# A change to a kernel

A Trainium2 kernel in raw Bass. Each change is traced through the code before it is run; then its result is given, and at the end why.

## The inputs

From the reference program:

~~~python
D_MODEL = 1024
BATCH = 1
SEQ = 256
DEPTH = 2
HG_HEADS = 4
HG_DK = 128
HG_DV = 128
HG_F = HG_HEADS * HG_DK
HG_V = HG_HEADS * HG_DV
HG_CHUNK = 64
SB_HEADS = 8
SB_DH = 64
SB_W = SB_HEADS * SB_DH
SB_BLOCK = 128
PEER_HEADS = 8
PEER_NKEYS = 128
PEER_N = PEER_NKEYS * PEER_NKEYS
PEER_DKEY = 128
PEER_TOPK = 16
PEER_TOK_BLOCK = 16
DN_ALPHA = (2.0 * DEPTH) ** 0.25
DN_BETA = (8.0 * DEPTH) ** -0.25
LN_EPS = 1e-5
RMS_EPS = 1e-6
IN_SIZES = (HG_F, HG_F, HG_V, HG_V, SB_W, SB_W, SB_W, D_MODEL, D_MODEL)
IN_WIDTH = sum(IN_SIZES)
IN_SPLITS = tuple(int(s) for s in np.cumsum(IN_SIZES)[:-1])
GRID_W = 64
CTX_LEN = 256
N_MIXERS = 2
N_HEADS = 16
N_KV_HEADS = 4
HEAD_DIM = D_MODEL // N_HEADS
GROUP = N_HEADS // N_KV_HEADS
Q_DIM = N_HEADS * HEAD_DIM
KV_DIM = N_KV_HEADS * HEAD_DIM
WINDOW = 128
BLOCK = 128
ROPE_THETA = 10000.0
ROPE_QUARTER = HEAD_DIM // 4
CONV_WIDTH = 3
D_FF = 2816
N_MOD = 9
NEG_INF = -1e30
HALF_STEP = 0.5
_drawn_inputs = setup_inputs
def setup_inputs(seed=0):
    out = dict(first_inputs(seed))
    for name, value in second_inputs(seed + 1).items():
        if name != "x":
            out[name + "_2"] = value
    return out
def setup_inputs(seed=0):
    import zlib
    import numpy as np
    out = dict(_drawn_inputs(seed))
    spreads = {}
    factors = {'b_ada': 4.563, 'lb_logits': 8.0, 'hg_norm_g': 32.316, 'attn_sink_2': 8.0}
    for name, (base, spread) in spreads.items():
        noise = np.random.default_rng([zlib.crc32(name.encode()), seed]).standard_normal(out[name].shape)
        drawn = base * np.exp(spread * noise) if base else spread * noise
        out[name] = jnp.asarray(drawn.astype(out[name].dtype))
    for name, factor in factors.items():
        out[name] = (out[name] * factor).astype(out[name].dtype)
    return out
~~~

## The kernel

This version passes the check below. Parts that the changes do not touch are left out, as marked.

~~~python
import math
from contextlib import ExitStack
import numpy as np
import concourse.bass as bass
from concourse import mybir
F32 = mybir.dt.float32
U32 = mybir.dt.uint32
F32R = mybir.dt.float32r
ALU = mybir.AluOpType
ACT = mybir.ActivationFunctionType
AX_X = mybir.AxisListType.X
P = 128
D = 1024
KC = D // P
SEQ = 256
TT = SEQ // P
DEPTH = 2
# ... lines 18 to 21 left out
SB_HEADS = 8
SB_DH = 64
PEER_HEADS = 8
TOPK = 16
# ... lines 26 to 28 left out
D_FF = 2816
FC = D_FF // P
# ... lines 31 to 36 left out
ADA_FIRST = 4
BESIDE_MIXERS = (12, 10)
MOD_BESIDE = 2
LEVELS = (64, 32, 16, 8, 4, 2, 1)
STRIP = 32
# ... lines 42 to 44 left out
V_BMOD = 0
# ... lines 46 to 51 left out
        self.sem = sem
        self.base = 0
    def at(self, k):
        return self.base + k
class Steps:
    def __init__(self, eng, count):
        self.eng, self.count, self.n = eng, count, count.base
    def tick(self, ins):
        ins.then_inc(self.count.sem, 1)
        self.n += 1
        self.count.base = self.n
    def wait(self):
        self.eng.wait_ge(self.count.sem, self.n)
    def link(self, ins):
        self.tick(ins)
        self.wait()
    def loop(self, turns, per_turn, body):
        start = self.n
        with self.eng.Fori(0, turns) as i:
            self.n = start + i * per_turn
            body(i)
        self.n = self.count.base = start + turns * per_turn
# ... lines 74 to 97 left out
        self.name, self.n, self.each, self.cols, self.last = name, n, chunks, cols, last
        self.source, self.split, self.first, self.index = source, split, first, index
# ... lines 100 to 112 left out
        self.order, self.landed_before, self.tiles = order, landed_before, 0
# ... lines 114 to 116 left out
        self.raw, self.hi, self.lo, self.whole = raw, hi, lo, whole
# ... lines 118 to 124 left out
        self.issued = 0
    def add(self, name, n, chunks, cols, source, split=True, last=None, deep=False):
        first = len(self.order)
# ... lines 128 to 152 left out
    def group(self, after=0):
        at = self.now + after
        return self.groups[at] if 0 <= at < len(self.groups) else None
    def split_before(self, g):
        return sum(o.n for o in self.groups if o.split and o.first < g.first)
    def whole_before(self, g):
        return sum(o.n for o in self.groups if not o.split and o.first < g.first)
# ... lines 160 to 171 left out
        at = g.starts(t, 2 * half)
        cols = slice((c0 - at) * g.cols, (c1 - at) * g.cols)
# ... lines 174 to 216 left out
        self.issued = 2
# ... lines 218 to 228 left out
        before = self.groups[self.groups.index(g) - 1]
# ... lines 230 to 249 left out
    def sections(self, pe, t, j, turn):
        g = self.group()
        slot, landed = g.place(t, j, turn)
        if g.split:
            for k in range(QUARTERS):
                pe.wait_ge(self.lo_made.sem, t * QUARTERS + (g.index * QUARTERS + k + 1))
                yield g.starts(t, k), g.chunks(t)[k], [
                    slots[:, k, 0:g.chunks(t)[k] * g.cols].rearrange("p (c n) -> p c n", n=g.cols)
                    for slots in (self.hi, self.lo)]
        else:
            for half in range(2):
                pe.wait_ge(self.landed[2 * slot + half], landed * 32 + 32)
                c0, c1 = g.starts(t, 2 * half), g.starts(t, 2 * half + 2)
                yield c0, c1 - c0, [self.part(g, t, slot, half, c0, c1)
                                    .rearrange("p (c n) -> p c n", n=g.cols)]
    def section_done(self, mm):
        mm.then_inc(self.used.sem if self.group().split else self.whole_used.sem, 1)
def columns(w, cols):
    if isinstance(cols, range):
        first, step = cols.start // 512, cols.step // 512
# ... lines 270 to 277 left out
DOWN_TILES = 6
def down_tiles(w):
    def source(t, c0, c1):
        unit, at = 2 * t + c0 // 4, c0 % 4
# ... lines 282 to 287 left out
def _build(nc, ctx, a, out):
    def sb(name, shape, dt=F32):
        return ctx.enter_context(nc.sbuf_tensor(name, shape, dt))
    def signal(name):
        return Signal(ctx.enter_context(nc.semaphore(name)))
    raw = sb("raw", [P, 4, 2 * QUARTER])
    split_base = nc.sbuf_base
    w_hi = sb("w_hi", [P, QUARTERS, QUARTER], F32R)
    w_lo = sb("w_lo", [P, QUARTERS, QUARTER], F32R)
    w_whole = nc.alloc_sbuf_tensor_at("w_whole", [P, 4, 2 * QUARTER], F32, offset=split_base)
# ... lines 298 to 305 stand in the diff
    ident = columns_in[:, 4 * P:5 * P]
    iota16 = columns_in[:, 5 * P:5 * P + TOPK]
    strip_sum = columns_in[:, 5 * P + TOPK:COLUMNS]
    tri = sb("tri", [P, P])
    before = sb("before", [P, P])
    before_neg = sb("before_neg", [P, P])
# ... lines 312 to 322 left out
    rows = sb("rows", [P, 3, D])
    context_kT = sb("context_kT", [P, 4, SEQ])
    context_v = sb("context_v", [P, TT, NKV * HD])
    ps = ctx.enter_context(nc.psum_tensor("ps", [P, 4, 1024], F32))
# ... lines 327 to 330 left out
    def begin_parts(name, size, dt=F32R, side_size=0):
# ... lines 332 to 334 left out
        if side_size:
            side = inner.enter_context(nc.sbuf_tensor(f"side_{name}", [P, side_size], F32))
        parts = None
        if size:
            parts = inner.enter_context(nc.sbuf_tensor(f"parts_{name}", [P, size], dt))
    def begin_stretch(name, arena_size, parts_size, side_size=0):
        nonlocal arena
        inner.close()
        outer.close()
        arena = outer.enter_context(nc.sbuf_tensor(f"arena_{name}", [P, arena_size], F32))
        begin_parts(name, parts_size, F32R, side_size)
    def carve(*shapes, of=None):
        whole = arena if of is None else of
        at, out_ = 0, []
        for shape in shapes:
            n = math.prod(shape)
            v = whole[:, at:at + n]
            if len(shape) > 1:
                names = [f"d{i}" for i in range(len(shape))]
                v = v.rearrange(f"p ({' '.join(names)}) -> p {' '.join(names)}",
                                **{m: s for m, s in zip(names[1:], shape[1:])})
            out_.append(v)
            at += n
        assert at <= whole.shape[1], (at, whole.shape)
        return out_
# ... lines 360 to 363 left out
    unit_free = [signal(f"unit_free_{u}") for u in range(2)]
    vec_step = signal("vec_step")
    act_step = signal("act_step")
# ... lines 367 to 373 left out
    act_ready = signal("act_ready")
# ... lines 375 to 381 left out
    GR = 8
    row_landed = [signal(f"rows_landed_{s}") for s in range(GR)]
    row_used = signal("row_used")
    turned = signal("turned")
# ... lines 386 to 389 left out
    sb_lost = signal("stick_losses_made")
    sb_summed = signal("stick_losses_summed")
    sb_left = signal("stick_rest_made")
    sb_weighed = signal("stick_weights_made")
    sb_valued = signal("stick_values_summed")
    sb_kept = signal("stick_values_kept")
# ... lines 396 to 406 left out
    summed = signal("summed")
# ... lines 408 to 433 left out
    x_normed = signal("x_normed")
# ... lines 435 to 440 stand in the diff
    context_gate_kept = signal("context_gate_row_kept")
# ... lines 442 to 445 left out
    weights = WeightStream(raw, w_hi, w_lo, w_whole, halves_landed, hi_made, lo_made, used, whole_used)
# ... lines 447 to 449 left out
    def modulation_tiles(*ranges):
        each = [(w_, t) for w_, t0, t1 in ranges for t in range(t0, t1)]
# ... lines 452 to 454 left out
    def add_block_1(l):
# ... lines 456 to 465 left out
        up = [w("w_up_a", l), w("w_up_b", l)]
# ... lines 467 to 483 left out
        at = MOD_BESIDE * l
# ... lines 485 to 535 left out
    with nc.Block(no_gpsimd_drain=True) as block:
# ... lines 537 to 541 left out
        def _(dve):
            dve.wait_ge(act_step.sem, act_step.base)
# ... lines 544 to 546 left out
    def unit_wait(eng, j, turn):
        eng.wait_ge(unit_free[j].sem, turn + unit_free[j].at(1))
# ... lines 549 to 561 left out
    def project_features(pe, t, bank, x_parts, j=None, turn=None, arrive=None):
        g = weights.group()
        last = sum(g.each) - 1
        if j is None:
            j, turn = t % 2, t // 2
        for start, n, parts in weights.sections(pe, t, j, turn):
            if arrive is not None:
                arrive(pe, start // 2)
            for b in range(g.cols // P):
                for c in range(n):
                    row = start + c
                    mm = product(pe, bank(b), [x[:, row, :] for x in x_parts],
# ... lines 574 to 579 stand in the diff
                for c in range(n):
                    group, row = divmod(8 * t + start + c, FC)
                    mm = product(pe, ps[:, unit + group, m * 512:(m + 1) * 512],
                                 [x[:, row, m * P:(m + 1) * P] for x in x_parts],
                                 [w_[:, c, :] for w_ in parts], False, row == 0, row == FC - 1)
            weights.section_done(mm)
    def project_by_token(pe, t, place, x_parts, first):
        g = weights.group()
        last = sum(g.each) - 1
        for m in range(TT):
            for start, n, parts in weights.sections(pe, t, t % 2, t // 2):
                for c in range(n):
                    row = start + c
# ... lines 593 to 598 left out
    def project_tokens(pe, t, place, x_parts, arrive=None):
        g = weights.group()
        last = sum(g.each) - 1
        for start, n, parts in weights.sections(pe, t, t % 2, t // 2):
            if arrive is not None:
                arrive(pe, start // 2)
            for m in range(TT):
                for c in range(n):
                    row = start + c
# ... lines 608 to 612 left out
    def blocks_of(unit):
        return lambda b: ps[:, unit, b * SEQ:(b + 1) * SEQ]
# ... lines 615 to 636 left out
        dst, bias = adacol[:, l, :], vcol[:, 0, V_BADA + 48 * l:V_BADA + 48 * (l + 1)]
        row = arena[:, 0:1024].rearrange("k (u n) -> k u n", u=2)
# ... lines 639 to 732 left out
            def arrive(pe, pair):
                pe.wait_ge(pair_split.sem, split_base + pair + 1)
# ... lines 735 to 791 left out
    def input_projection(block, l, qa, sg, km, ia, ga, qb, kb, vb, B, cleared, beside_columns, arrive):
# ... lines 793 to 828 left out
        def _(dve):
# ... lines 830 to 840 left out
            for t in range(n):
# ... lines 842 to 859 left out
                if t == 5:
                    dve.wait_ge(act_ready.sem, act_ready.at(1))
                    g = ga.rearrange("p t n -> p (t n)")
                    dve.tensor_tensor(g, ps[:, t % 2, :], g, ALU.mult) \
                       .then_inc(unit_free[t % 2].sem, 1)
                else:
                    dst = flat.get(t, tokens.get(t)).rearrange("p h t -> p (h t)")
                    dve.tensor_copy(dst, ps[:, t % 2, :]).then_inc(unit_free[t % 2].sem, 1)
# ... lines 868 to 872 left out
    class StickBreaking:
        GROUPS = SB_HEADS // 2
        WIDTH = SEQ + P
        def __init__(self, qb, kb, vb, obT, Y, L, S):
            self.qb, self.kb, self.vb, self.obT = qb, kb, vb, obT
# ... lines 878 to 886 stand in the diff
                    at = slice(64 * n, 64 * n + 64)
                    mm = pe.matmul(self.bank[n][:, cols], self.kb[at, g, keys], self.qb[at, g, queries],
                                   start=True, stop=True)
            mm.then_inc(sb_scored.sem, 1)
        def sums(self, pe, g):
            pe.wait_ge(sb_lost.sem, sb_lost.at(g + 1))
            for n in range(2):
                u, L = self.bank[n], self.L
                pe.matmul(u[:, 0:SEQ], tri[:], L[:, n, 0:SEQ], start=True, stop=False)
                pe.matmul(u[:, P:SEQ], ones[:], L[:, n, SEQ:], start=False, stop=True)
                mm = pe.matmul(u[:, SEQ:], tri[:], L[:, n, SEQ:], start=True, stop=True)
# ... lines 898 to 917 stand in the diff
            act.wait_ge(sb_left.sem, sb_left.at(g + 1))
            act.activation(self.S, self.S, ACT.Exp).then_inc(sb_weighed.sem, 1)
        def losses(self, dve, v, g):
            L = self.L
# ... lines 922 to 948 stand in the diff
        def keep_gate(act, t):
# ... lines 950 to 957 stand in the diff
            def _(sp):
# ... lines 959 to 979 stand in the diff
                    for b in range(blocks):
                        mm = pe.matmul(ps[:, (n + 1) % 2, b * P:(b + 1) * P],
# ... lines 982 to 997 stand in the diff
                        b = h * TT + t
                        dst = ps[:, 1, t * 512 + h * P:t * 512 + (h + 1) * P]
                        mm = pe.matmul(dst, scores[:, b * P:(b + 1) * P], ia[:, t, h * P:(h + 1) * P],
# ... lines 1001 to 1006 left out
            def between(pe, pair):
                if pair == 2:
                    pe.wait_ge(vec_ready.sem, vec_ready.at(4 + NL))
                    for h in range(HG_HEADS):
                        for t in range(TT):
                            mm = pe.transpose(ps[:, 0, h * SEQ + t * P:h * SEQ + (t + 1) * P],
# ... lines 1013 to 1026 stand in the diff
                act.activation(stat[:, 8:16], stat[:, 0:8], ACT.Sqrt).then_inc(act_ready.sem, 1)
                beside.keep_rows(act)
            @block.vector
            def _(dve):
# ... lines 1031 to 1033 left out
                def take(n):
                    dve.wait_ge(pe_done.sem, pe_done.at(n + 1))
                    mask = level_mask[:, n, :].unsqueeze(1).to_broadcast([P, blocks, P])
# ... lines 1037 to 1039 left out
                for n, m in enumerate(LEVELS):
                    nb = 1024 // (2 * m)
                    def halves(ap):
                        r = ap.rearrange("p (b two m) -> p b two m", two=2, m=m)
                        return r[:, :, 0, :], r[:, :, 1, :]
                    b_lo, b_hi = halves(B)
                    e_lo, e_hi = halves(E)
                    mid = b_lo[:, :, m - 1:m].to_broadcast([P, nb, m])
# ... lines 1048 to 1058 stand in the diff
                        dve.wait_ge(pe_done.sem, pe_done.at(n + 1))
                    v.link(dve.tensor_tensor(halves(qe)[1], halves(q_all)[1], e_hi, ALU.mult))
                    dve.tensor_tensor(halves(ke)[0], halves(k_all)[0], e_lo, ALU.mult) \
                       .then_inc(vec_ready.sem, 1)
                    dve.wait_ge(vec_ready.sem, vec_ready.at(1 + n))
                    if n % 2:
                        stick.rest(dve, v, n // 2)
                tiles = [ap.rearrange("p (h t m) -> p h t m", t=TT, m=P) for ap in (B, E, qe, ke, q_all, k_all)]
                tb, te, tq, tk, tqa, tka = tiles
# ... lines 1068 to 1075 stand in the diff
                dve.tensor_tensor(tk[:, :, 0, :], tka[:, :, 0, :], te[:, :, 0, :], ALU.mult) \
                   .then_inc(vec_ready.sem, 1)
                take(NL)
                stick.rest(dve, v, NL // 2)
                dve.wait_ge(pe_done.sem, pe_done.at(NL + 2))
                dve.tensor_copy(cross[:], ps[:, 0, 0:512]).then_inc(vec_ready.sem, 1)
                dve.wait_ge(pe_done.sem, pe_done.at(NL + 3))
# ... lines 1083 to 1091 left out
                dve.wait_ge(act_ready.sem, act_ready.at(2 + NL))
# ... lines 1093 to 1098 left out
                dve.wait_ge(pe_done.sem, pe_done.at(4 + NL))
# ... lines 1100 to 1357 left out
        def arrive(pe, pair):
            pe.wait_ge(pair_split.sem, split_base + pair + 1)
        return arrive
    def ln_cols(at, group, l, k):
        first = at + (2 * l + k) * KC
        return vcol[:, group, first:first + KC]
    def peer_queries(block, l, hf_tok, pqT, keys, keysT, sc, arrive):
# ... lines 1365 to 1398 left out
        def _(act):
# ... lines 1400 to 1409 left out
            act.copy(rows[:, 1, :], ps[:, 3, :]).then_inc(act_ready.sem, 1)
            act.wait_ge(pe_done.sem, pe_done.at(3))
            act.copy(keysT.rearrange("p h n -> p (h n)"), ps[:, 2, :]).then_inc(act_ready.sem, 1)
# ... lines 1413 to 1431 left out
    class SideModulation:
        HOME = STRIP - 3
        def __init__(self, conditions, targets):
            self.conditions, self.targets = conditions, targets
# ... lines 1436 to 1442 stand in the diff
            v.tick(dve.tensor_copy(self.wide[:, :, self.HOME:self.HOME + self.conditions],
                                   cond[:, :, 0:self.conditions]))
        def halves(self, pe, first, last):
            for n in range(first, min(last, 2 * self.tiles)):
                t, half = n // 2, n % 2
                if half == 0:
                    self.sections = weights.sections(pe, t, t % 2, t // 2)
                start, chunks, (part,) = next(self.sections)
                at = self.HOME - self.conditions * t
                mm = strip_products(pe, 3, start, part, chunks, self.wide[:, :, at:at + STRIP], t == 0)
                weights.section_done(mm)
        def keep_rows(self, act):
            product_wait(act, self.tiles - 1)
            act.copy(self.row, ps[:, 3, 0:512]).then_inc(mod_rows.sem, 1)
# ... lines 1457 to 1534 left out
        tiles, mod_tensor, mod_scalar = modulation_programs(
            l, rows[:, 0, :].rearrange("k (u n) -> k u n", u=2))
# ... lines 1537 to 1649 left out
    HEADS = 2 * TT * PEER_HEADS
    EXPERT_UNIT = 2
    SHARE = 2
    SHARED = TOPK // SHARE
# ... lines 1654 to 1714 left out
        def use(self, dve, head, first, last, turn=0):
# ... lines 1716 to 1807 left out
    def fetching(block, experts, heads, rows_ahead=0):
# ... lines 1809 to 1815 left out
    def close_layer(block, l, experts):
        last = l == DEPTH - 1
        first, heads = experts.done, HEADS - experts.done
        late = max(first, HEADS - PEER_HEADS)
        looped = late - first
        assert looped % 2 == 0
        normed = y_tok
# ... lines 1823 to 1829 stand in the diff
            at = c // 2 % 2 * 512 + c % 2 * P
            return ps[:, later_units[c // 4], at:at + P]
        summed_at, normed_at, turned_at, split_at = (24, 26, 28, 29) if last else (27, 28, 29, 30)
        if last:
            scale, shift = mod_cols(0, 1, 0), lambda c: modcol[:, 0, c, 0:1]
        else:
            scale, shift = adacol[:, 1, 8:16], lambda c: bcol[:, c:c + 1]
# ... lines 1837 to 1841 left out
        def _(pe):
# ... lines 1843 to 1849 left out
            for q in range(late, HEADS):
                experts.shared_rows(pe, q, 0, (q - late) % 2,
                                    q == max(experts.helped, HEADS - PEER_HEADS))
                if q == turned_at:
# ... lines 1854 to 1856 left out
                    mm.then_inc(turned.sem, 1)
# ... lines 1858 to 2077 left out
        def arrive(pe, pair):
            pe.wait_ge(pair_split.sem, split_base + pair + 1)
        return arrive
    def gate_up(name, h, hff, silu, experts, heads):
        weights.begin(f"gu_{name}")
        with nc.Block(no_gpsimd_drain=True) as block:
# ... lines 2084 to 2088 left out
            def _(pe):
                def tile(t, j, turn):
                    unit_wait(pe, j % 2, turn * 2 + j // 2)
# ... lines 2092 to 2094 left out
            def _(act):
                def tile(t, j, turn):
                    split_ahead(act=act, tile=(t, j, turn))
                    product_wait(act, t)
                    unit_wait(act, j, turn)
# ... lines 2100 to 2103 left out
            def _(dve):
                def tile(t, j, turn):
# ... lines 2106 to 2109 left out
                    dve.tensor_tensor(hff[0][:, bass.ds(t * 512, 512)], silu[:, j, :],
                                      ps[:, j, 512:1024], ALU.mult).then_inc(unit_free[j].sem, 1)
                with_last(11, dve, tile)
        experts.end_phase(heads)
# ... lines 2114 to 2120 stand in the diff
            weights.feed(sp)
        @block.tensor
# ... lines 2123 to 2160 stand in the diff
    def gate_columns(dve, gate, gain, weight):
        dve.scalar_tensor_tensor(out=bcol[:], in0=gate, scalar=weight, in1=gain,
# ... lines 2163 to 2166 left out
    def token_norm(parts_y, scale, shift, gain, full, gate):
        normed = y_tok
        def register(block):
            split_first = weights.first_tile(weights.group()) if parts_y else None
            @block.tensor
            def _(pe):
# ... lines 2173 to 2175 left out
                broadcast_row(pe, lambda c: bcol[:, c:c + 1], 1).then_inc(gate_row_made.sem, 1)
# ... lines 2177 to 2192 left out
            def _(act):
# ... lines 2194 to 2196 left out
                s_ = Steps(act, act_step)
                for t in range(TT):
                    if parts_y:
                        act.wait_ge(x_added.sem, x_added.at(t + 1))
                    s_.link(act.activation(rows[:, 1 + t, :], x_tok[:, t, :], ACT.Square,
# ... lines 2202 to 2207 stand in the diff
                    for c in (2 * pair, 2 * pair + 1):
                        ins = act.activation(full[:, c, :],
# ... lines 2210 to 2217 stand in the diff
                if parts_y:
                    sum_squares(dve, parts_y)
                gate_columns(dve, *gate)
# ... lines 2221 to 2233 left out
                for pair in range(KC // 2):
# ... lines 2235 to 2237 left out
                    dve.tensor_tensor(hT_lo[:, at, :], full[:, at, :], hT_hi[:, at, :].bitcast(F32),
                                      ALU.subtract).then_inc(pair_split.sem, 1)
# ... lines 2240 to 2251 left out
            def arrive(pe, pair):
                pe.wait_ge(pair_split.sem, split_base + pair + 1)
# ... lines 2254 to 2278 left out
        cols = slice(g * width, (g + 1) * width)
# ... lines 2280 to 2293 left out
    def down(name, hff, experts, heads, row, helped=False):
# ... lines 2295 to 2334 left out
    def keep_context_gate(act):
        act.wait_ge(pe_done.sem, pe_done.at(1))
        act.copy(rows[:, 0, :], ps[:, 3, :]).then_inc(context_gate_kept.sem, 1)
# ... lines 2338 to 2343 left out
    def token_down(block, name, hff):
# ... lines 2345 to 2348 left out
        last = DOWN_TILES - 1
        made = hidden_made.base - 11
        @block.sync
        def _(sp):
# ... lines 2353 to 2358 stand in the diff
                project_down(pe, t, parts, 2)
        @block.scalar
# ... lines 2361 to 2413 left out
    def token_out(block, name, h, ready=None):
# ... lines 2415 to 2493 left out
        at = V_NG + (l * 6 + k) * KC
# ... lines 2495 to 2503 left out
    def ffn(name, parts_y, l, k, gain, closing=None):
# ... lines 2505 to 2516 stand in the diff
        h, hff = carve((KC, SEQ), (D_FF * TT,), of=parts)
        silu = rows[:, 0, :].rearrange("p (u n) -> p u n", u=2)
# ... lines 2519 to 2526 left out
        at = V_CW + k * KC + c
        return vcol[:, 3, at:at + 1]
    def conv_projection(h, b_gate, u, up, experts, heads):
        weights.begin("conv_z")
        with nc.Block(no_gpsimd_drain=True) as block:
# ... lines 2532 to 2536 left out
            def _(pe):
                for t in range(6):
                    unit_wait(pe, t % 2, t // 2)
                    project_features(pe, t, blocks_of(t % 2), h)
            @block.scalar
            def _(act):
                for t in range(4):
                    product_wait(act, t)
                    dst = b_gate[:, 4 * t:4 * t + 4, :] if t < 2 else u[:, 4 * (t - 2):4 * (t - 1), :]
                    act.copy(dst, ps[:, t % 2, :].rearrange("p (b t) -> p b t", t=SEQ)) \
                       .then_inc(unit_free[t % 2].sem, 1)
# ... lines 2548 to 2610 left out
        arrive, row_kept = entry(block)
# ... lines 2612 to 2709 left out
        b_gate, u, up, y = carve((KC, SEQ), (KC, SEQ), (KC, SEQ + 2), (KC, SEQ))
# ... lines 2711 to 2716 left out
        h, b_gate, up = carve((KC, SEQ), (KC, SEQ), (KC, SEQ + 2), of=parts)
# ... lines 2718 to 2723 left out
    def rotate(dve, v, t, heads, out_, src, cos, sin, tmp, halves=(0, 1)):
# ... lines 2725 to 2810 left out
        arrive, row_kept = entry(block)
# ... lines 2812 to 2876 left out
            def scores(k):
                i, t = divmod(k, 2)
                if k >= 2:
                    pe.wait_ge(expd.sem, expd.at(k - 1))
                if k == 8:
                    pe.wait_ge(heads_copied.sem, heads_copied.at(TT))
                kv = i // 2
                bank = [ps[:, t, e * 512:(e + 1) * 512] for e in range(2)]
                half = [slice(64 * e, 64 * e + 64) for e in range(2)]
                chunk = [kv // 2 + (0 if e == kv % 2 else 2) for e in range(2)]
                q = [qkT[half[e], i, t * P:(t + 1) * P] for e in range(2)]
                for e in range(2):
                    pe.matmul(bank[e][:, 256:512], q[e], kzT[half[e], chunk[e], :],
                              start=True, stop=True)
                for e in range(2):
                    pe.matmul(bank[e][:, 0:256], q[e], qkT[half[e], 8 + chunk[e], :],
                              start=True, stop=False, skip_group_check=True)
                at = (1 - t) * P
                for e in range(2):
                    mm = pe.matmul(bank[e][:, at:at + P], ident[:], band[:, t, :],
                                   start=False, stop=True, skip_group_check=True)
                mm.then_inc(scored.sem, 1)
# ... lines 2899 to 2907 left out
            def values(k):
                i, t = divmod(k, 2)
                pe.wait_ge(copied.sem, copied.at(2 * k + 2))
                if k in (8, 12):
                    pe.wait_ge(cols_ready.sem, cols_ready.at(k // 4 - 1))
                if k == 4:
                    pe.wait_ge(heads_copied.sem, heads_copied.at(TT))
                kv = i // 2
                at = i % 4 * SEQ + t * P
                for c in range(4):
                    v = (vx if c < 2 else vz)[:, c % 2, kv * HD:(kv + 1) * HD]
                    for e in range(2):
                        mm = pe.matmul(ps[64 * e:64 * e + 64, 3, at:at + P], v, pT[:, k % 2, e, c, :],
                                       start=(c == 0), stop=(c == 3), skip_group_check=True)
                mm.then_inc(summed.sem, 1)
# ... lines 2923 to 3031 left out
    for l in range(DEPTH):
# ... lines 3033 to 3060 left out
        Y, L, S = [ap[:, 0:2 * StickBreaking.WIDTH].rearrange("p (n w) -> p n w", n=2)
# ... lines 3062 to 3065 left out
        hf_tok, index, gate, small, rest = carve((TT, D), (TT, PEER_HEADS, TOPK),
                                                 (TT, PEER_HEADS, TOPK), (128,), (8576,))
# ... lines 3068 to 3106 left out
    scores, qk, rot, vx, qkT, cos, sin, tmp, band, sink, less_sink, pT = carve(
        (2, 2, 512), (TT, 24, HD), (TT, 24, HD), (TT, 256), (12, SEQ), (TT, 2, 16), (TT, 2, 16),
        (8 * 32,), (TT, P), (NQ,), (NQ,), (2, 2, 4, P))
# ... lines 3110 to 3159 left out
    rows = np.zeros((4, P, P), np.float32)
    def put(g, at, name, part=slice(None)):
# ... lines 3162 to 3200 left out
~~~

## The check

Each version is built for the chip and then run in the instruction-level simulator with its race detector on. The run must end, and the outputs must be finite and agree with the reference within bounds. A version can fail by a data race, a semaphore race, a deadlock, NaN or inf, wrong values, a read of memory that it has not written, or a refusal by the build. The simulator fills memory that was never written with NaN and refuses most reads of bytes that still belong to an earlier tile.

## Change 1, to the kernel above

~~~diff
--- before.py
+++ after.py
@@ -298,8 +298,8 @@
     x_tok = sb("x_tok", [P, TT, D])
     z_tok = sb("z_tok", [P, TT, D])
     y_tok = sb("y_tok", [P, TT, D])
-    hT_hi = sb("hT_hi", [P, KC, SEQ], F32R)
-    hT_lo = sb("hT_lo", [P, KC, SEQ], F32R)
+    hT_both = sb("hT", [P, 2, KC, SEQ], F32R)
+    hT_hi, hT_lo = hT_both[:, 0], hT_both[:, 1]
     hT = (hT_hi, hT_lo)
     columns_in = sb("columns", [P, COLUMNS])
     vcol = columns_in[:, 0:4 * P].rearrange("p (g n) -> p g n", g=4)
@@ -435,6 +435,8 @@
     pair_turned = signal("pair_turned")
     pair_modulated = signal("pair_modulated")
     pair_split = signal("pair_split")
+    lows_kept = signal("low_halves_kept")
+    gates_added = signal("gate_halves_added")
     gate_columns_made = signal("gate_columns_made")
     gate_row_made = signal("gate_row_made")
     gate_row_kept = signal("gate_row_kept")
@@ -574,6 +576,25 @@
                                  [w_[:, c, b * P:(b + 1) * P] for w_ in parts], True,
                                  row == 0 and b % 2 == 0, row == last)
             weights.section_done(mm)
+    def project_wide(pe, t, j, turn, arrive=None):
+        g = weights.group()
+        last = sum(g.each) - 1
+        for start, n, (high, low) in weights.sections(pe, t, j, turn):
+            if arrive is not None:
+                arrive(pe, start // 2)
+            for b in range(g.cols // P):
+                both = ps[:, 2 * j + b // 2, b % 2 * 512:(b % 2 + 1) * 512]
+                for c in range(n):
+                    row = start + c
+                    cols = slice(b * P, (b + 1) * P)
+                    pe.matmul(both.rearrange("p (k t) -> p k t", k=2), high[:, c, cols],
+                              hT_both[:, :, row, :], start=row == 0, stop=False,
+                              skip_group_check=True)
+                    mm = pe.matmul(both[:, 0:SEQ], low[:, c, cols], hT_hi[:, row, :],
+                                   start=False, stop=row == last, skip_group_check=True)
+            weights.section_done(mm)
+    def quads_of(j):
+        return ps[:, 2 * j:2 * j + 2, :].rearrange("p u (b k t) -> p (u b) k t", b=2, k=2)
     def project_down(pe, t, x_parts, unit):
         for start, n, parts in weights.sections(pe, t, t % 2, t // 2):
             for m in range(TT):
@@ -878,9 +899,12 @@
             self.Y, self.L, self.S = Y, L, S
             self.bank = [ps[:, 2, n * 512:n * 512 + self.WIDTH] for n in range(2)]
             self.banks = ps[:, 2, :].rearrange("p (h n) -> p h n", h=2)[:, :, 0:self.WIDTH]
+            self.summed = ps[:, 3, 512:512 + SEQ]
+        def edges(self, ap):
+            return ap.rearrange("p h (k s) -> p h k s", s=P)[:, :, 0:3:2, :]
         def scores(self, pe, g):
             if g:
-                pe.wait_ge(sb_kept.sem, sb_kept.at(g))
+                pe.wait_ge(sb_left.sem, sb_left.at(g))
             for keys, queries, cols in ((slice(0, P), slice(0, SEQ), slice(0, SEQ)),
                                         (slice(P, SEQ), slice(P, SEQ), slice(SEQ, self.WIDTH))):
                 for n in range(2):
@@ -898,20 +922,23 @@
             mm.then_inc(sb_summed.sem, 1)
         def values(self, pe, g):
             pe.wait_ge(sb_weighed.sem, sb_weighed.at(g + 1))
+            if g:
+                pe.wait_ge(sb_kept.sem, sb_kept.at(g))
             for n in range(2):
                 h = 2 * g + n
-                dst = ps[64 * n:64 * n + 64, 2, 0:SEQ]
+                dst = self.summed[64 * n:64 * n + 64, :]
                 pe.matmul(dst, self.vb[:, 0, h * 64:(h + 1) * 64], self.S[:, n, 0:SEQ],
                           start=True, stop=False, skip_group_check=True)
                 mm = pe.matmul(dst[:, P:SEQ], self.vb[:, 1, h * 64:(h + 1) * 64], self.S[:, n, SEQ:],
                                start=False, stop=True, skip_group_check=True)
             mm.then_inc(sb_valued.sem, 1)
-        def logs(self, act, g):
+        def sizes(self, act, s_, g):
             scale = 1.0 / math.sqrt(SB_DH)
-            s_ = Steps(act, act_step)
             act.wait_ge(sb_scored.sem, sb_scored.at(g + 1))
             act.activation(self.Y, self.banks, ACT.Copy, scale=scale)
-            s_.link(act.activation(self.L, self.banks, ACT.Abs, scale=scale))
+            s_.tick(act.activation(self.L, self.banks, ACT.Abs, scale=scale))
+        def logs(self, act, s_):
+            s_.wait()
             s_.link(act.activation(self.L, self.L, ACT.Exp, scale=-1.0))
             act.activation(self.L, self.L, ACT.Ln, bias=1.0).then_inc(sb_logged.sem, 1)
         def weights(self, act, g):
@@ -922,27 +949,26 @@
             dve.wait_ge(sb_logged.sem, sb_logged.at(g + 1))
             v.link(dve.scalar_tensor_tensor(out=L, in0=self.Y, scalar=0.0, in1=L,
                                             op0=ALU.max, op1=ALU.add))
-            mask = before[:].unsqueeze(1).to_broadcast([P, 2, P])
-            v.link(dve.tensor_tensor(L[:, :, 0:P], L[:, :, 0:P], mask, ALU.mult))
-            dve.tensor_tensor(L[:, :, SEQ:], L[:, :, SEQ:], mask, ALU.mult).then_inc(sb_lost.sem, 1)
+            mask = before[:].unsqueeze(1).unsqueeze(1).to_broadcast([P, 2, 2, P])
+            dve.tensor_tensor(self.edges(L), self.edges(L), mask, ALU.mult).then_inc(sb_lost.sem, 1)
         def rest(self, dve, v, g):
             S = self.S
             dve.wait_ge(sb_summed.sem, sb_summed.at(g + 1))
             v.link(dve.tensor_tensor(S, self.Y, self.banks, ALU.subtract))
-            neg = before_neg[:].unsqueeze(1).to_broadcast([P, 2, P])
-            v.link(dve.tensor_tensor(S[:, :, 0:P], S[:, :, 0:P], neg, ALU.add))
-            dve.tensor_tensor(S[:, :, SEQ:], S[:, :, SEQ:], neg, ALU.add).then_inc(sb_left.sem, 1)
+            neg = before_neg[:].unsqueeze(1).unsqueeze(1).to_broadcast([P, 2, 2, P])
+            dve.tensor_tensor(self.edges(S), self.edges(S), neg, ALU.add).then_inc(sb_left.sem, 1)
         def keep(self, dve, v, g):
             dve.wait_ge(sb_valued.sem, sb_valued.at(g + 1))
             hi, lo = [o[:, g, :] for o in self.obT]
-            v.link(dve.tensor_copy(hi, ps[:, 2, 0:SEQ]))
-            dve.tensor_tensor(lo, ps[:, 2, 0:SEQ], hi.bitcast(F32), ALU.subtract) \
+            v.link(dve.tensor_copy(hi, self.summed))
+            dve.tensor_tensor(lo, self.summed, hi.bitcast(F32), ALU.subtract) \
                .then_inc(sb_kept.sem, 1)
         def end(self):
             for signal_ in (sb_scored, sb_logged, sb_lost, sb_summed, sb_left, sb_weighed, sb_valued,
                             sb_kept):
                 signal_.base += self.GROUPS
-    BESIDE_LEVELS = ((2, 3, 3, 3, 3, 3, 3, 2, 2), (2, 2, 3, 2, 3, 2, 3, 2, 1))
+    BESIDE_VALUES = ((2, 3, 3, 3), (2, 3, 3, 3))
+    BESIDE_LEVELS = ((2, 1, 2, 1, 2, 1, 2, 2), (2, 1, 1, 1, 1, 0, 1, 2))
     def mixers(l, qa, sg, km, ia, ga, oaT, tmp, beside, stick, gates):
         B, E, qe, ke, scores, cross, o, sq = tmp
         blocks = HG_HEADS * TT
@@ -950,8 +976,7 @@
             g = gates[:, t * 4:(t + 1) * 4, :].rearrange("p b t -> p (b t)")
             act.activation(g, ps[:, (t + 1) % 2, :], ACT.Sigmoid).then_inc(unit_free[(t + 1) % 2].sem, 1)
         NL = len(LEVELS)
-        turns = [sum(BESIDE_LEVELS[l][:n]) for n in range(NL + 3)]
-        assert turns[-1] == 2 * beside.tiles
+        assert sum(BESIDE_VALUES[l]) + sum(BESIDE_LEVELS[l]) == 2 * beside.tiles
         ahead = weights.first_tile(weights.named(f"gates{l}"))
         with nc.Block(no_gpsimd_drain=True) as block:
             @block.sync
@@ -959,21 +984,25 @@
                 beside.feed(sp)
             @block.tensor
             def _(pe):
+                issued = [0]
+                def fill(n):
+                    beside.halves(pe, issued[0], issued[0] + n)
+                    issued[0] += n
                 def stick_step(n):
                     g = n // 2
-                    if n % 2 == 0:
-                        if g:
-                            stick.scores(pe, g)
-                    else:
+                    if n % 2:
                         stick.sums(pe, g)
+                        return
+                    stick.scores(pe, g)
+                    if g:
+                        stick.values(pe, g - 1)
+                    fill(BESIDE_VALUES[l][g])
                 for h in range(HG_HEADS):
                     for t in range(TT):
                         b = h * TT + t
                         mm = pe.matmul(ps[:, 0, b * P:(b + 1) * P], km[:, h, t * P:(t + 1) * P],
                                        qa[:, h, t * P:(t + 1) * P], start=True, stop=True)
                 mm.then_inc(pe_done.sem, 1)
-                stick.scores(pe, 0)
-                beside.halves(pe, 0, turns[1])
                 for n in range(NL):
                     stick_step(n)
                     pe.wait_ge(vec_ready.sem, vec_ready.at(1 + n))
@@ -982,16 +1011,14 @@
                                        ke[:, b * P:(b + 1) * P], qe[:, b * P:(b + 1) * P],
                                        start=True, stop=True)
                     mm.then_inc(pe_done.sem, 1)
-                    beside.halves(pe, turns[n + 1], turns[n + 2])
-                    if n % 2:
-                        stick.values(pe, n // 2)
+                    fill(BESIDE_LEVELS[l][n])
                 stick_step(NL)
                 pe.wait_ge(vec_ready.sem, vec_ready.at(1 + NL))
                 for h in range(HG_HEADS):
                     mm = pe.matmul(ps[:, 0, h * P:(h + 1) * P], ke[:, 2 * h * P:(2 * h + 1) * P],
                                    qe[:, (2 * h + 1) * P:(2 * h + 2) * P], start=True, stop=True)
                 mm.then_inc(pe_done.sem, 1)
-                beside.halves(pe, turns[NL + 1], turns[NL + 2])
+                fill(BESIDE_LEVELS[l][NL])
                 pe.wait_ge(vec_ready.sem, vec_ready.at(2 + NL))
                 for t in range(TT):
                     for h in range(HG_HEADS):
@@ -1013,14 +1040,18 @@
                                               o[:, t, h * P:(h + 1) * P], ident[:])
                     mm.then_inc(pe_done.sem, 1)
                 if pair == 3:
+                    pe.wait_ge(sb_kept.sem, sb_kept.at(stick.GROUPS))
                     beside.turn_rows(pe)
             @block.scalar
             def _(act):
+                s_ = Steps(act, act_step)
                 for n in range(NL + 1):
+                    if n % 2 == 0:
+                        stick.sizes(act, s_, n // 2)
                     act.wait_ge(cols_ready.sem, cols_ready.at(1 + n))
                     act.activation(E[:], E[:], ACT.Exp).then_inc(act_ready.sem, 1)
                     if n % 2 == 0:
-                        stick.logs(act, n // 2)
+                        stick.logs(act, s_)
                     else:
                         stick.weights(act, n // 2)
                 act.wait_ge(vec_ready.sem, vec_ready.at(3 + NL))
@@ -1048,11 +1079,11 @@
                     v.tick(dve.tensor_tensor(e_hi, b_hi, mid, ALU.subtract))
                     v.wait()
                     dve.tensor_tensor(e_lo, mid, b_lo, ALU.subtract).then_inc(cols_ready.sem, 1)
+                    if n % 2:
+                        stick.losses(dve, v, n // 2)
                     if n >= 1:
                         take(n - 1)
-                    if n % 2:
-                        stick.losses(dve, v, n // 2)
-                    elif n:
+                    if n and n % 2 == 0:
                         stick.keep(dve, v, n // 2 - 1)
                     dve.wait_ge(act_ready.sem, act_ready.at(1 + n))
                     if n >= 1:
@@ -1068,8 +1099,8 @@
                 v.link(dve.tensor_copy(te[:, :, 1, :], tb[:, :, 1, :]))
                 dve.tensor_tensor(te[:, :, 0, :], tb[:, :, 0, P - 1:P].to_broadcast([P, HG_HEADS, P]),
                                   tb[:, :, 0, :], ALU.subtract).then_inc(cols_ready.sem, 1)
+                stick.losses(dve, v, NL // 2)
                 take(NL - 1)
-                stick.losses(dve, v, NL // 2)
                 dve.wait_ge(act_ready.sem, act_ready.at(1 + NL))
                 dve.wait_ge(pe_done.sem, pe_done.at(NL + 1))
                 v.link(dve.tensor_tensor(tq[:, :, 1, :], tqa[:, :, 1, :], te[:, :, 1, :], ALU.mult))
@@ -1436,7 +1467,7 @@
             self.tiles = sum(n for n, _, _, _ in targets)
             self.wide = side[:, 0:2 * STRIP * KC].rearrange("p (c n) -> p c n", c=KC)
             self.row = side[:, 2 * STRIP * KC:2 * STRIP * KC + 512]
-            self.turned = ps[:, 3, 512:512 + 4 * STRIP].rearrange("p (b n) -> p b n", n=STRIP)
+            self.turned = ps[:, 3, 512 + SEQ:512 + SEQ + 4 * STRIP].rearrange("p (b n) -> p b n", n=STRIP)
             assert self.tiles * conditions <= STRIP
         def spread(self, dve, v):
             v.link(dve.memset(self.wide, 0.0))
@@ -1823,7 +1854,7 @@
         modulated = parts[:, 2048:4096].rearrange("p (c t) -> p c t", t=SEQ)
         ahead = weights.first_tile(weights.group())
         pairs = KC // 2
-        later_units = (2 if last else 3, 1)
+        later_units = (2, 3) if last else (3, 1)
         def turned_place(t, c):
             if t == 0:
                 return ps[:, 0, c * P:(c + 1) * P]
@@ -2114,7 +2145,7 @@
         act_ready.base += 11
         units_used(11)
         weights.end()
-    def token_gate_up(block, name, hff, silu, prod, arrive, row_kept):
+    def token_gate_up(block, name, hff, silu, prod, gate, up, lows, arrive, row_kept):
         weights.begin(f"gu_{name}")
         @block.sync
         def _(sp):
@@ -2123,38 +2154,47 @@
         def _(pe):
             def tile(t, j, turn):
                 unit_wait(pe, j, turn)
-                if row_kept is not None and isinstance(t, int) and t == 1:
+                if row_kept is not None and isinstance(t, int) and t == 0:
                     row_kept(pe)
-                project_features(pe, t, blocks_of(j), hT, j, turn,
-                                 arrive if isinstance(t, int) and t == 0 else None)
+                project_wide(pe, t, j, turn, arrive if isinstance(t, int) and t == 0 else None)
             in_pairs(11, pe, tile, 1)
         @block.scalar
         def _(act):
             def tile(t, j, turn):
                 split_ahead(act=act, tile=(t, j, turn))
                 product_wait(act, t)
-                unit_wait(act, j, turn)
-                act.activation(silu[:, j, :], ps[:, j, 0:512], ACT.Silu) \
-                   .then_inc(act_ready.sem, 1)
+                act.copy(lows[:, j].rearrange("p (b t) -> p b t", t=SEQ), quads_of(j)[:, :, 1, :])                    .then_inc(lows_kept.sem, 1)
+                act.wait_ge(gates_added.sem, gates_added.at(1) + t)
+                act.activation(silu[:, j, :], gate[:, j, :], ACT.Silu).then_inc(act_ready.sem, 1)
             with_last(11, act, tile)
         @block.vector
         def _(dve):
             v = Steps(dve, vec_step)
             start = v.n
+            def add_halves(out_, j, first):
+                blocks = slice(first, first + 2)
+                return dve.tensor_tensor(out_.rearrange("p (b t) -> p b t", t=SEQ),
+                                         quads_of(j)[:, blocks, 0, :],
+                                         lows[:, j].rearrange("p (b t) -> p b t", t=SEQ)[:, blocks, :],
+                                         ALU.add)
             def tile(t, j, turn):
                 split_ahead(dve=dve, tile=(t, j, turn))
+                dve.wait_ge(lows_kept.sem, lows_kept.at(1) + t)
+                add_halves(gate[:, j, :], j, 0).then_inc(gates_added.sem, 1)
+                add_halves(up[:, j, :], j, 2).then_inc(unit_free[j].sem, 1)
+                at = bass.ds(t * 512, 512)
                 dve.wait_ge(act_ready.sem, act_ready.at(1) + t)
-                at = bass.ds(t * 512, 512)
-                dve.tensor_tensor(prod[:, j, :], silu[:, j, :], ps[:, j, 512:1024],
-                                  ALU.mult).then_inc(unit_free[j].sem, 1)
                 dve.wait_ge(unit_free[j].sem, turn + unit_free[j].at(2))
-                v.n = start + t
+                v.n = start + 2 * t
+                v.link(dve.tensor_tensor(prod[:, j, :], silu[:, j, :], up[:, j, :], ALU.mult))
                 v.link(dve.tensor_copy(hff[0][:, at], prod[:, j, :]))
                 dve.tensor_tensor(hff[1][:, at], prod[:, j, :], hff[0][:, at].bitcast(F32),
                                   ALU.subtract).then_inc(hidden_made.sem, 1)
             with_last(11, dve, tile)
-            vec_step.base = start + 11
+            vec_step.base = start + 22
         act_ready.base += 11
+        lows_kept.base += 11
+        gates_added.base += 11
         hidden_made.base += 11
         units_used(11)
         weights.end()
@@ -2202,6 +2242,8 @@
                                            accum_out=stat[:, 8 + t:9 + t]))
                     act.activation(stat[:, 10 + t:11 + t], stat[:, 8 + t:9 + t], ACT.Sqrt,
                                    bias=eps[:], scale=1.0 / D).then_inc(x_rooted.sem, 1)
+                act.wait_ge(gate_row_made.sem, gate_row_made.at(1))
+                act.copy(rows[:, 0, :], ps[:, 1, :]).then_inc(gate_row_kept.sem, 1)
                 act.wait_ge(cols_ready.sem, cols_ready.at(1))
                 for pair in range(KC // 2):
                     act.wait_ge(pair_turned.sem, pair_turned.at(pair + 1))
@@ -2210,8 +2252,6 @@
                                              ps[:, 2 + c // 4, c % 4 * SEQ:(c % 4 + 1) * SEQ],
                                              ACT.Identity, bias=shift(c), scale=scol[:, c:c + 1])
                     ins.then_inc(pair_modulated.sem, 1)
-                act.wait_ge(gate_row_made.sem, gate_row_made.at(1))
-                act.copy(rows[:, 0, :], ps[:, 1, :]).then_inc(gate_row_kept.sem, 1)
             @block.vector
             def _(dve):
                 v = Steps(dve, vec_step)
@@ -2353,6 +2393,7 @@
             weights.feed(sp)
         @block.tensor
         def _(pe):
+            unit_wait(pe, 1, 0)
             for t in range(DOWN_TILES):
                 if t < 3:
                     pe.wait_ge(hidden_made.sem, made + min(11, 4 * t + 4))
@@ -2505,12 +2546,12 @@
         with nc.Block(no_gpsimd_drain=True) as block:
             if closing:
                 arrive, row_kept = closing(block), None
-            begin_stretch(f"ffn_{name}", 2048, 2 * D_FF * TT)
+            begin_stretch(f"ffn_{name}", 6144, 2 * D_FF * TT)
             hff = carve((D_FF * TT,), (D_FF * TT,), of=parts)
-            silu, prod = carve((2, 512), (2, 512))
+            silu, prod, gate, up, lows = carve((2, 512), (2, 512), (2, 512), (2, 512), (2, 1024))
             if not closing:
                 arrive, row_kept = enter(parts_y, l, k, gain, 0.5)(block)
-            token_gate_up(block, name, hff, silu, prod, arrive, row_kept)
+            token_gate_up(block, name, hff, silu, prod, gate, up, lows, arrive, row_kept)
             token_down(block, name, hff)
         return 2
     def context_ffn(name, l, k, gain, experts, heads, helped=False):
~~~

### Trace

1. Hunks in order.
- hT_hi and hT_lo become halves of one tensor `hT_both` [P,2,KC,SEQ].
- Signals `lows_kept` and `gates_added` are added.
- `project_wide` and `quads_of(j)` are added: PSUM units 2j and 2j+1, four 512-column banks.
- Stick: `summed` is ps[:,3,512:768], `edges` is added, `scores` waits on sb_left, `values` waits on sb_kept, and `logs` splits into `sizes` and `logs`.
- Mixers: new fill counts, values(g-1) after scores(g), a sb_kept wait before `turn_rows`, `sizes` before the level Exp, `losses` before `take`.
- `turned` moves to columns 768:896 of unit 3.
- `later_units` becomes (2,3) for the last layer.
- `token_gate_up`: new buffers, waits and counts.
- `token_norm`: the gate row copy moves earlier.
- `token_down`: `unit_wait(pe, 1, 0)`.
- ffn: the arena grows from 2048 to 6144 floats.

2. hT. `hT_both[:, 0]` is a [P,8,256] view, and the printed uses (`hT_hi[:, at, :]`, `.bitcast(F32)`) act on views. Bytes are unchanged at 16 KiB.

3. `project_wide` arithmetic. For b=0..3 the output is ps[:, 2j+b//2, b%2*512 : +512], exactly one 2 KiB bank, as the Trainium skill requires of one matmul. At row 0, `start=row == 0` clears that bank and writes high·hi to columns 0:256 and high·lo to 256:512. The second matmul, `start=False`, adds low·hi to columns 0:256. No other group uses the bank, so the bits stay set through the last row. The sum of both halves is the three products of a split multiply. Columns 256:512 never get a stop. The flag has no effect on the chip according to the skill, and `skip_group_check=True` is set on both matmuls.

4. `quads_of`. `(u b)` has strides 1024 and 512, one dimension of step 512 and count 4. Blocks 0,1 are gate and 2,3 are up, matching the old 0:512 and 512:1024 split. `add_halves` takes one PSUM and one SBUF input, which is legal.

5. Tile 0 of `token_gate_up`. PE fills units 0,1. ACT passes `product_wait`, copies the lows, and lows_kept reaches at(1). DVE waits `lows_kept.at(1) + t`, adds gate (gates_added), then adds up (unit_free[0] reaches at(2)). ACT waits gates_added, runs Silu, act_ready reaches at(1). DVE waits act_ready and `turn + unit_free[j].at(2)`, its own up add, so `up` is complete before `prod` reads it. Two links then follow.

6. Counts. `v.n = start + 2 * t`: t=0 links to start+1 and +2, t=5 to +11 and +12, t=10 to +21 and +22. `vec_step.base = start + 22` agrees. lows_kept, gates_added and act_ready each advance by 11.

7. Reuse at t+2, same j. Could ACT overwrite lows[j] while DVE reads it? ACT needs PE's tile t+2, which waits on the unit_free given by the up add that reads lows last. Gate: DVE writes it for t+2 after waiting act_ready of t. Silu: ACT writes after gates_added of t+2, issued after DVE waited out prod of t. PSUM: the unit_free increment follows lows_kept, so both ACT's and DVE's reads are behind it. These close.

8. Units 1, 2 and 3 are not named by unit_free[0] at tile 0. In `token_norm` the gate row is in unit 1, and `row_kept(pe)` now runs at t == 0. Transposes lie in units 2,3, and tile 1 follows tile 0, whose `arrive` calls wait for all four pair_splits, so those reads are over.

9. Moved gate row copy. Could ACT waiting for gate_row_made block the chain? DVE issues `sum_squares` and `gate_columns` first; PE's `broadcast_row` precedes the lines left out after it; ACT has already issued x_rooted. Nothing printed makes the row depend on later ACT work. The overwrite of rows[:,0,:] comes after DVE's `gate_columns` and, by ACT's own waits on x_added, after the x additions. No cycle appears.

10. `close_layer`, last. Old places (2,1) would meet tile 0 in unit 1; the new (2,3) keep t=1 transposes out of units 0,1. Tile 1 enters 2,3 after the splits. What else uses unit 3 late in that block is left out.

11. `token_down` writes units 2,3, last used by t=9 with j=1. After `units_used(11)`, `unit_wait(pe, 1, 0)` is reached once the j=1 tiles are freed. Tile 10 is in units 0,1, apart from `project_down(..., 2)`.

12. Fill counts. Layer 0: 2+3+3+3=11, plus 2+1+2+1+2+1+2+2=13, is 24 = 2·12. Layer 1: 11+9=20 = 2·10. All old `turns` uses printed are replaced.

13. Deadlock by hand. n=0: PE runs scores(0), scored=1, fills, waits vec_ready 1. DVE gives cols_ready 1; ACT runs sizes(0), Exp (act_ready 1), logs (logged 1); DVE gives vec_ready 1; PE gives pe_done 2. n=1: PE sums(0) waits lost 1; DVE runs losses(0) before take, lost=1, then vec_ready 2 and rest(0), left=1; ACT weights(0), weighed=1. n=2: PE scores(1) on left 1, values(0) on weighed 1, then vec_ready 3. DVE keep(0) meets valued 1; ACT sizes(1) meets scored 2. n=4: values(1) needs kept 1, already given. n=6: scores(3), values(2); DVE keep(2). Tail: ACT logs(3) at n=6; DVE losses(3) before take(6); PE sums(3) gives summed 4; rest(3). It runs through. values(3) and keep(3) are in lines left out.

14. Stick reuse without the sb_kept wait in scores. Y and bank: sizes(g) follows scored g+1, which follows left g, so rest(g-1) has finished with Y and unit 2. L: left g follows summed g, so PE has finished reading it. Could rest(g) overwrite S while values(g-1) reads it? rest(g) waits `sb_summed.at(g + 1)`, raised by sums(g), issued after values(g-1); the skill states matmuls complete in program order. Closed.

15. Unit 3 bank 1. `values` partitions 0-63 and 64-127 are different quadrants, so the two starts do not clear each other. Keep reads it while `halves` writes bank 0 of the unit: different banks. `turn_rows` shares bank 1, behind `sb_kept.at(stick.GROUPS)`. Columns 768+128=896 fit.

16. ACT steps: the Abs tick, then `s_.wait()` before Exp on L. The E Exp between them touches other bytes. One `s_` carries n across groups.

17. `edges`: [P,2,2,128] with steps 384, 256, 1 and k in {0,2}, i.e. columns 0:128 and 256:384, the old pair. Three free dimensions fit a three-operand instruction of 3-D patterns. The old second link is not needed, as a single write now follows the first link.

18. Arena: 1024+1024+1024+1024+2048 = 6144, equal to the carve. Growth is 16 KiB; the total cannot be formed, since QUARTER and several allocations are left out. Where `full` lies is also unseen.

19. Weighing. No fault follows from the printed lines. The riskiest new access is PE's tile 0 into unit 1, closed by `row_kept(pe)` at t == 0 and by the (2,3) units; the next is S, closed by the sb_summed wait. Unseen space and unit 3 use in `close_layer` leave some doubt. The forecast is a pass.

Verdict before the run: it passes the check (chance of passing: 76 in 100).

### Result

The version passed the check. It also gave the right result on a Trainium2 chip.

## Why change 1 passed

A near version failed with a data race:

~~~text
PsumBankConflict: PSUM bank conflict (core 0): PE WRITE(ps) and the earlier Activation READ(ps) both use PSUM bank 2, partitions 0-31, and nothing orders them: the earlier instruction is Activation instruction #791 and engine PE is only synchronized with Activation instructions through #787.
Prior Instruction I-17307 : ACT Activation out=[dt.float32@parts_context_1_set+3456:[[7680, 128], [1, 128]]] in=[dt.float32@ps_set+1152:[[4096, 128], [1, 128]], dt.float32@modcol_set+10:[[288, 128], [1, 1]], dt.float32@scol_set+5:[[8, 128], [1, 1]], 0] func=ActivationFunctionType.Identity  update:S[pair_modulated]++1
[cut]
~~~

From that version to this one:

~~~diff
--- before.py
+++ after.py
@@ -1855,5 +1855,5 @@
         ahead = weights.first_tile(weights.group())
         pairs = KC // 2
-        later_units = (2 if last else 3, 1)
+        later_units = (2, 3) if last else (3, 1)
         def turned_place(t, c):
             if t == 0:
~~~

The likeliest break is the first tile of `project_wide`, which now writes units 0 and 1 where `project_features` wrote unit 0 alone. Its `arrive(pe, start // 2)` lets the first section go once pair 0 is split, and block b=2 of that section writes ps[:, 1, 0:512], bank 2.

The near version kept `later_units = (2 if last else 3, 1)`. With `last` true, chunks 4 to 7 of t=1 then lie in unit 1. The message's read at ps+1152 is unit 1, columns 128:256. scol+5 makes it chunk 5, in pair 2, and its output at parts+3456 is 2048 + 5·256 + 128, the t=1 half of `modulated`. The message does not name the PE instruction; likely it is this tile's block 2, held only by the wait for pair 0.

`later_units = (2, 3) if last else (3, 1)` puts those chunks in unit 3. Tile 1 writes units 2 and 3 only after tile 0 has waited for all four pairs. Before the change, unit 1 was first written by tile 1, after the same waits.

The rule is in the message and in the Trainium skill's page on PSUM: two engines on one bank and quadrant need an order. The skill calls an overlap a `PSUM_COLLISION`; no chip run of the near version is shown.

The trace in hindsight. The forecast was right. Step 10 decided it: "Old places (2,1) would meet tile 0 in unit 1" is what the near run reports, and step 8 gives the order that makes units 2 and 3 safe. The recounts agree: fills of 24 and 20 match the sums of the old `BESIDE_LEVELS`, and `vec_step`, the 6144-float arena and the columns to 896 hold. Steps 9, 10, 13 and 18 rested partly on left-out lines: the rest of the `token_norm` PE block, late use of unit 3 in `close_layer`, values(3) and keep(3), and the space total. The pass settles these for the simulator, and the chip run gave the right result.

To carry over. When a projection's first tile is widened to more PSUM banks while its input chunks are still released pair by pair, check which chunks not yet read lie in the newly written banks, since the first section waits for the first pair alone.
